# A change to a kernel

A Trainium2 kernel in Tile for eight cores. Each change is traced through the code before it is run; then its result is given, and at the end why.

## The inputs

From the reference program:

~~~python
D_MODEL = 1024
BATCH = 1
SEQ = 256
DEPTH = 2
N_META = 16
BLOCK = 128
N_PAD = BLOCK - N_META
FOX_HEADS = 8
FOX_HEAD_DIM = D_MODEL // 16
FOX_WIDTH = FOX_HEADS * FOX_HEAD_DIM
GLA_HEADS = 4
GLA_WIDTH = D_MODEL // 2
GLA_DV = GLA_WIDTH // GLA_HEADS
GLA_DK = GLA_DV // 2
GLA_KWIDTH = GLA_HEADS * GLA_DK
GLA_GATE_RANK = 16
GLA_GATE_TEMP = 16.0
D_FF = ((8 * D_MODEL // 3 + 127) // 128) * 128
RMS_EPS = 1e-6
SPLIT_SIZES = (FOX_WIDTH, FOX_WIDTH, FOX_WIDTH, FOX_HEADS, GLA_KWIDTH, GLA_KWIDTH, GLA_WIDTH, GLA_GATE_RANK, GLA_WIDTH, D_MODEL, D_MODEL)
N_IN = 3 * FOX_WIDTH + FOX_HEADS + 2 * GLA_KWIDTH + 2 * GLA_WIDTH + GLA_GATE_RANK + 2 * D_MODEL
kernel_name = "hybrid_fox_gla_macaron_meta"
_drawn_inputs = setup_float32
def setup_float32(seed: int = 0) -> dict:
    key = jax.random.key(0)
    ks = jax.random.split(key, 21)
    def nrm(k, shape, scale):
        return jax.random.normal(k, shape, jnp.float32) * scale
    def gain(k):
        return 1.0 + nrm(k, (DEPTH, D_MODEL), 0.02)
    return {
        "x": nrm(ks[0], (BATCH, SEQ, D_MODEL), 1.0),
        "meta_tokens": nrm(ks[1], (N_META, D_MODEL), 1.0),
        "w_in": nrm(ks[2], (DEPTH, D_MODEL, N_IN), D_MODEL ** -0.5),
        "w_alpha_up": nrm(ks[3], (DEPTH, GLA_GATE_RANK, GLA_KWIDTH), GLA_GATE_RANK ** -0.5),
        "b_alpha": nrm(ks[4], (DEPTH, GLA_KWIDTH), 0.1),
        "b_f": 2.0 + nrm(ks[5], (DEPTH, FOX_HEADS), 0.1),
        "g_gla_out": 1.0 + nrm(ks[6], (DEPTH, GLA_WIDTH), 0.02),
        "w_fox_o": nrm(ks[7], (DEPTH, FOX_WIDTH, D_MODEL), FOX_WIDTH ** -0.5),
        "w_gla_o": nrm(ks[8], (DEPTH, GLA_WIDTH, D_MODEL), GLA_WIDTH ** -0.5),
        "w_out": nrm(ks[9], (DEPTH, D_MODEL, D_MODEL), D_MODEL ** -0.5),
        "w_ffn1_gu": nrm(ks[10], (DEPTH, D_MODEL, 2 * D_FF), D_MODEL ** -0.5),
        "w_ffn1_down": nrm(ks[11], (DEPTH, D_FF, D_MODEL), D_FF ** -0.5),
        "w_ffn2_gu": nrm(ks[12], (DEPTH, D_MODEL, 2 * D_FF), D_MODEL ** -0.5),
        "w_ffn2_down": nrm(ks[13], (DEPTH, D_FF, D_MODEL), D_FF ** -0.5),
        "g_pre_ffn1": gain(ks[14]),
        "g_post_ffn1": gain(ks[15]),
        "g_pre_mix": gain(ks[16]),
        "g_post_mix": gain(ks[17]),
        "g_pre_ffn2": gain(ks[18]),
        "g_post_ffn2": gain(ks[19]),
    }
def setup_float32(seed=0):
    import zlib
    import numpy as np
    out = dict(_drawn_inputs(seed))
    spreads = {}
    factors = {'g_gla_out': 3.001, 'g_pre_ffn2': 3.949, 'g_post_ffn2': 5.633, 'b_f': 25.488}
    for name, (base, spread) in spreads.items():
        noise = np.random.default_rng([zlib.crc32(name.encode()), seed]).standard_normal(out[name].shape)
        drawn = base * np.exp(spread * noise) if base else spread * noise
        out[name] = __import__('jax').numpy.asarray(drawn.astype(out[name].dtype))
    for name, factor in factors.items():
        out[name] = (out[name] * factor).astype(out[name].dtype)
    return out
def setup_inputs():
    return {k: jnp.asarray(v).astype(jnp.bfloat16) for k, v in setup_float32(0).items()}
~~~

## The kernel

This version passes the check below. Parts that the changes do not touch are left out, as marked.

~~~python
from concourse import mybir
import concourse.bass as bass
A = mybir.AluOpType
F = mybir.ActivationFunctionType
AX = mybir.AxisListType
BF = mybir.dt.bfloat16
F32 = mybir.dt.float32
G8 = [list(range(8))]
DEPTH = 2
ISSUE = 1.15
CLEAR = 0.4
RATE = 1100.0
CAP = 800.0
LEAD = 0.0
HOP = 0.75
GAPS = {
    ("ACT", "PE"): 0.16, ("DVE", "PE"): 0.09, ("PE", "ACT"): 0.2, ("PE", "DVE"): 0.2,
    ("ACT", "DVE"): 0.14, ("DVE", "ACT"): 0.13,
}
def gap(a, b):
    return GAPS.get((a, b), 0.06 if a == b else 0.14)
SLACK = 0.1
START = {"PE": 2.6, "ACT": 1.5, "DVE": 4.5, "Pool": 6.0}
DM = 1024
DFF = 2816
OFF_FQ, OFF_FK, OFF_FV, OFF_FF = 0, 512, 1024, 1536
OFF_GQ, OFF_GK, OFF_GV, OFF_GA = 1544, 1800, 2056, 2568
OFF_GR, OFF_MA, OFF_MB = 2584, 3096, 4120
NEG = -1.0e30
class Op:
    def __init__(self, eng, dur, reads, writes, emit):
        self.eng, self.dur, self.reads, self.writes, self.emit = eng, dur, reads, writes, emit
        self.wire = 0.0
        self.cols = 0.0
        self.open = set()
        self.preds, self.succs = [], []
        self.banks = sorted({r[0] for r in reads + writes if r[0].startswith("ps")})
def rect(ap):
    size = 2 if ap.dtype == BF else 4
    step, parts = ap.ap[0]
    p0, f0 = divmod(ap.offset, step)
    span = 1 + sum((n - 1) * st for st, n in ap.ap[1:])
    return ap.tensor.name, p0, p0 + parts, f0 * size, (f0 + span) * size
def elems(ap):
    n = 1
    for d in ap.shape[1:]:
        n *= d
    return n
class Plan:
    def __init__(self, nc):
        self.nc = nc
        self.ops = []
        self.seen = {}
        self.ready = {}
        self.loads = []
        self.wire0 = 0.0
        self.lead = 0.0
    def add(self, op):
        for kind, rects in ((False, op.reads), (True, op.writes)):
            for r in rects:
# ... lines 61 to 75 left out
    def place_loads(self, order):
        busy = sorted((op.sent - op.wire, op.sent) for op in order if op.wire)
        t = self.wire0
        for ld in self.loads:
            for a, b in busy:
                if a - CLEAR < t + ld.dur and t < b:
                    t = b
            ld.start = t
            t += ld.dur
            self.ready[ld.name] = t + 1.5
    def plan_all(self):
        for _ in range(4):
            order = self.schedule()
            self.place_loads(order)
        return order
# ... lines 91 to 101 left out
        def earliest(o):
            t = max(o.at, free[o.eng])
            for b in o.banks:
                for eng, end in used.get(b, {}).items():
                    if eng != o.eng:
                        t = max(t, end + gap(eng, o.eng))
            return t
# ... lines 109 to 132 left out
    def __init__(self, name, dur, emit):
        self.name, self.dur, self.emit = name, dur, emit
class Engine:
    def __init__(self, plan, name, real):
        self.plan, self.name, self.real = plan, name, real
    def __getattr__(self, method):
        real = getattr(self.real, method)
# ... lines 140 to 148 left out
            psum = any(a.tensor.name.startswith("ps") for a in aps)
# ... lines 150 to 153 left out
                if not ins[0].tensor.name.startswith("ps"):
# ... lines 155 to 174 left out
    def __init__(self, plan, real):
        self.plan, self.real, self.calls = plan, real, []
    def matmul(self, out, lhsT, rhs, start, stop):
        self.calls.append((out, lhsT, rhs, start, stop))
        if not stop:
            return
        calls, self.calls = self.calls, []
        self.block(calls)
# ... lines 183 to 191 left out
        def emit():
            for o, a, b, st, sp in calls:
                i = self.real.matmul(o, lhsT=a, rhs=b, start=st, stop=sp)
            return i
# ... lines 196 to 198 left out
    def transpose(self, out, in_, ident):
        op = Op("PE", max(0.03, in_.shape[0] * 0.000513), [rect(in_)], [rect(out)], lambda: self.real.transpose(out, in_, ident))
        self.plan.add(op)
class Stream:
    def __init__(self, name, n, off, kt, nch, chunk, tiles):
        self.name = name
        self.n = n
        self.nt = 8 * n
        self.off = off
        self.kt = kt
        self.tiles = tiles
        self.chunk = chunk
        self.nch = nch
SA = Stream("a", 18, 0, 72, 2, 72, [(0, 72), (72, 72)])
SB = Stream("b", 16, 144, 128, 2, 64, [(0, 128)])
STREAMS = [SA, SB]
def input_shard_spec():
    return {
        "w_ffn1_down": (None, ("core_a", "core_b", "hbm"), None),
        "w_ffn2_down": (None, ("core_a", "core_b", "hbm"), None),
        "w_out": (None, ("core_a", "core_b", "hbm"), None),
    }
def kernel(tc, ins, outs):
    nc = tc.nc
    out = outs[0]
    V, S, P, T = nc.vector, nc.scalar, nc.gpsimd, nc.tensor
    S.preload_act_table_set("natural_log_exp_and_others")
    pid = nc.partition_id()
    odd = pid % 2
    head = pid // 2
    with (
        tc.sbuf_pool(name="wt", bufs=1) as wp,
        tc.sbuf_pool(name="const", bufs=1) as cp,
        tc.sbuf_pool(name="xch", bufs=1) as xp,
        tc.sbuf_pool(name="work", bufs=1) as wk,
        tc.psum_pool(name="ps", bufs=1) as pp,
        tc.tile_pool(name="dr", bufs=1, space=bass.MemoryType.DRAM) as dp,
    ):
        banks = {n: [pp.tile([128, 512], F32, name=f"ps{n}{i}") for i in range(4)] for n in "ab"}
        first = (pid + 7) // 8
        xb = cp.tile([16, DM], BF, name="xb")
        xa = cp.tile([18, 2, DM], BF, name="xa")
        gain_names = ["g_pre_ffn1", "g_post_ffn1", "g_pre_mix", "g_post_mix", "g_pre_ffn2", "g_post_ffn2"]
        grow0 = cp.tile([16, 128], BF, name="grow0")
        grow = cp.tile([98, 128], BF, name="grow")
        nc.scalar.dma_start(out=grow0[:], in_=ins[gain_names[0]].rearrange("l (m p) -> (l m) p", p=128))
        nc.sync.dma_start(out=xa[:, 0, :], in_=ins["x"][0, bass.ds(nc.s_assert_within(pid * 18 - first * 16, 0, 110), 18), :])
        nc.scalar.dma_start(out=xa[0:16, 1, :], in_=ins["meta_tokens"][:, :])
        nc.scalar.dma_start(out=xa[16:18, 1, :], in_=ins["x"][0, 0:2, :])
        nc.scalar.dma_start(out=xb[:], in_=ins["x"][0, bass.ds(pid * 16 + 128, 16), :])
        def load_gains():
            for i, gname in enumerate(gain_names):
                nc.sync.dma_start(
                    out=grow[16 * i:16 * i + 16, :],
                    in_=ins[gname].rearrange("l (m p) -> (l m) p", p=128),
                )
            for c0 in (0, 64):
                nc.sync.dma_start(out=grow[96:98, c0:c0 + 64], in_=ins["g_gla_out"][:, bass.ds(pid * 64, 64)])
        onesd = cp.tile([128, 128], BF, name="onesd")
        V.memset(onesd[:], 1.0 / DM)
        onesv = cp.tile([128, 128], BF, name="onesv")
        V.memset(onesv[:], 1.0 / 128)
        onesr = cp.tile([128, 144], BF, name="onesr")
        V.memset(onesr[:], 1.0)
        eps = cp.tile([128, 1], F32, name="eps")
        V.memset(eps[:], 1e-6)
        sgn = cp.tile([128, 1], F32, name="sgn")
        V.memset(sgn[0:64, :], 1.0 / 16)
        V.memset(sgn[64:128, :], -1.0 / 16)
        ident = cp.tile([128, 128], BF, name="ident")
        P.memset(ident[:], 1.0)
        P.affine_select(out=ident[:], in_=ident[:], pattern=[[1, 128]], compare_op=A.is_equal, fill=0.0, base=0, channel_multiplier=-1)
        pick = cp.tile([18, 3, 18], BF, name="pick")
        V.memset(pick[:], 0.0)
        V.tensor_copy(pick[:, 1, :], ident[0:18, 0:18])
        mine = cp.tile([18, 2, 18], BF, name="mine")
        flatpick = pick[:].rearrange("p a j -> p (a j)")
        V.tensor_copy(mine[:].rearrange("p a j -> p (a j)"), flatpick[:, bass.ds(first * 18, 36)])
        wgu, wdn = {}, {}
        wmix, wv, wcomb, wo, small = {}, {}, {}, {}, {}
        early = [4]
        SYNC = mybir.DependencyInfo(mybir.DependencyClass.Sync, mybir.DependencyReason.DATA)
# ... lines 281 to 284 left out
        plan.ready[grow[:].tensor.name] = 13.0
        def load(dst, src, small=False):
            n = dst.shape[0] * elems(dst)
            run = src.shape[-1] * 2
            dur = max(n * 2 / (340e3 if run >= 512 else 180e3), n // src.shape[-1] * 0.00044 if run < 64 else 0.0)
            def emit():
                return nc.sync.dma_start(out=dst, in_=src)
            if early[0] > 0:
                early[0] -= 1
                emit()
                plan.wire0 = max(plan.wire0, arrival[0]) + dur
                arrival[0] = plan.wire0
                plan.ready[dst.tensor.name] = arrival[0] + 1.5
                return
            plan.loads.append(Load(dst.tensor.name, dur, emit))
        def load_ffn(l, f):
            gu = ins[f"w_ffn{f}_gu"][l].rearrange("(k p) c -> p k c", p=128)
            g = wp.tile([128, 8, 384], BF, name=f"wg{l}{f}")
            u = wp.tile([128, 8, 384], BF, name=f"wu{l}{f}")
            d = wp.tile([128, 3, DM], BF, name=f"wd{l}{f}")
            V.memset(g[:, :, 352:384], 0.0)
            V.memset(u[:, :, 352:384], 0.0)
            for w, off in ((g, 0), (u, DFF)):
                for k in (0, 4):
                    load(w[:, k:k + 4, 0:352], gu[:, k:k + 4, bass.ds(pid * 352 + off, 352)])
            dn = ins[f"w_ffn{f}_down"][l]
            load(d[:, 0:2, :], dn[0:256, :].rearrange("(k p) c -> p k c", p=128))
            load(d[0:96, 2, :], dn[256:352, :])
            wgu[l, f] = (g, u)
            wdn[l, f] = d
        def load_mix(l):
            wi = ins["w_in"][l].rearrange("(k p) c -> p k c", p=128)
            w = wp.tile([128, 8, 768], BF, name=f"wm{l}")
            v = wp.tile([128, 8, 192], BF, name=f"wv{l}")
            fc = cp.tile([128, 8, 1], BF, name=f"fc{l}")
            bg = cp.tile([1, 129], BF, name=f"bg{l}")
            al = cp.tile([16, 128], BF, name=f"al{l}")
            V.memset(w[:, :, 144:192], 0.0)
            def ld(dst, off, n):
                load(dst, wi[:, :, bass.ds(off, n)])
            ld(w[:, :, 192:256], pid * 64 + OFF_GR, 64)
            load(w[:, :, 128:144], wi[:, :, OFF_GA:OFF_GA + 16])
            load(fc[:], wi[:, :, bass.ds(pid + OFF_FF, 1)], small=True)
            load(bg[:, 0:1], ins["b_f"][l:l + 1, bass.ds(pid, 1)], small=True)
            for c0 in (0, 64):
                load(al[:, c0:c0 + 64], ins["w_alpha_up"][l][:, bass.ds(head * 64, 64)], small=True)
                load(bg[:, 1 + c0:65 + c0], ins["b_alpha"][l:l + 1, bass.ds(head * 64, 64)], small=True)
            ld(w[:, :, 256:320], pid * 64 + OFF_FQ, 64)
            ld(w[:, :, 320:384], pid * 64 + OFF_FK, 64)
            ld(w[:, :, 384:448], head * 64 + OFF_GQ, 64)
            ld(w[:, :, 448:512], head * 64 + OFF_GK, 64)
            ld(v[:, :, 0:64], pid * 64 + OFF_FV, 64)
            ld(v[:, :, 64:128], pid * 64 - odd * 128 + (64 + OFF_GV), 64)
            ld(v[:, :, 128:192], pid * 64 + OFF_GV, 64)
            for c0, off in ((512, OFF_MA), (640, OFF_MB)):
                for k in (0, 4):
                    load(w[:, k:k + 4, c0:c0 + 128], wi[:, k:k + 4, bass.ds(pid * 128 + off, 128)])
            wc = wp.tile([128, 8, 128], BF, name=f"wc{l}")
            for p0, nm in ((0, "w_fox_o"), (64, "w_gla_o")):
                load(wc[p0:p0 + 64, :, :], ins[nm][l].rearrange("(r p) c -> p r c", p=64)[:, :, bass.ds(pid * 128, 128)])
            o = wp.tile([128, DM], BF, name=f"wo{l}")
            load(o[:], ins["w_out"][l])
            wmix[l], wv[l], wcomb[l], wo[l] = w, v, wc, o
            small[l] = (fc, bg, al)
        for l in range(DEPTH):
            load_ffn(l, 1)
            if l == 0:
                load_gains()
            load_mix(l)
            load_ffn(l, 2)
        gains = cp.tile([128, 98], F32, name="gains")
        ghalf = cp.tile([128, 98], F32, name="ghalf")
        def early_gain():
            gps = banks["b"][2][:].bitcast(BF)[:, 0:16]
            T.transpose(gps, grow0[:], ident[0:16, 0:16])
            V.tensor_copy(gains[:, 0:16], gps)
        def all_gains():
            gps = banks["b"][3][:].bitcast(BF)[:, 0:98]
            T.transpose(gps, grow[:], ident[0:98, 0:98])
            V.tensor_copy(gains[:, 16:98], gps[:, 16:98])
            V.tensor_scalar(ghalf[:, 16:98], gains[:, 16:98], 0.5, None, op0=A.mult)
        def gain(which, l, half=False):
            i = gain_names.index(which)
            src = ghalf if half else gains
            return src[:, 16 * i + 8 * l:16 * i + 8 * l + 8]
        fmask, gmask, bmask = {}, {}, {}
        def make_masks():
            for s in STREAMS:
                for ti, (t0, tn) in enumerate(s.tiles):
                    keys = s.off + t0 + tn
                    m = cp.tile([tn, keys], F32, name=f"fm{s.name}{ti}")
# ... lines 376 to 378 left out
            for s in STREAMS:
                nt_, tn, c = len(s.tiles), s.tiles[0][1], s.chunk
                per = tn // c
                m = cp.tile([tn, nt_, tn], F32, name=f"gm{s.name}")
# ... lines 383 to 388 left out
                gmask[s.name] = m
        hres = {}
        state = {}
        class Work:
            held = {}
            def tile(self, shape, dtype, name, tag):
                if tag not in self.held:
                    self.held[tag] = (wk.tile(shape, dtype, name=tag), list(shape))
                t, was = self.held[tag]
                assert was == list(shape), tag
                return t
        work = Work()
        for s in STREAMS:
            hres[s.name] = cp.tile([128, 8, s.n], F32, name=f"h{s.name}")
        def bcm(ap, s):
            return ap.unsqueeze(2).to_broadcast([128, 8, s.n])
        def bcn(ap, s):
            return ap.unsqueeze(1).to_broadcast([128, 8, s.n])
        def rms(s, sq, bank):
            ps = banks[s.name][bank][:, 256:256 + s.n]
            for m in range(8):
                T.matmul(ps, lhsT=onesd[:], rhs=sq[:, m, :], start=(m == 0), stop=(m == 7))
            return ps
        def rstd(s, ps):
            ln = work.tile([128, s.n], F32, name="ln", tag=f"ln{s.name}")
            S.activation(ln[:], ps, F.Ln, bias=eps[:, 0:1])
            r = work.tile([128, s.n], F32, name="rstd", tag=f"rstd{s.name}")
            S.activation(r[:], ln[:], F.Exp, scale=-0.5)
            return r
        def pre_norm(s, g):
            h = hres[s.name]
            sq = work.tile([128, 8, s.n], BF, name="sq", tag=f"sq{s.name}")
            S.activation(sq[:], h[:], F.Square)
            hg = work.tile([128, 8, s.n], F32, name="hg", tag=f"hg{s.name}")
            V.tensor_tensor(hg[:], h[:], bcm(g, s), A.mult)
            ps = rms(s, sq, 3)
            r = rstd(s, ps)
            hn = work.tile([128, 8, s.n], BF, name="hn", tag=f"hn{s.name}")
            V.tensor_tensor(hn[:], hg[:], bcn(r[:], s), A.mult)
            state["hn", s.name] = hn
        def reduce_norm(s, yr, g):
            h = hres[s.name]
            o = banks[s.name][1][:, 0:s.nt]
            for r in range(8):
                T.matmul(o, lhsT=ident[:], rhs=yr[:, r, :, :], start=(r == 0), stop=(r == 7))
            y = o.rearrange("p (m j) -> p m j", m=8)
            sq = work.tile([128, 8, s.n], BF, name="sq", tag=f"sq{s.name}")
            S.activation(sq[:], y, F.Square)
            yg = work.tile([128, 8, s.n], F32, name="yg", tag=f"yg{s.name}")
            V.tensor_tensor(yg[:], y, bcm(g, s), A.mult)
            ps = rms(s, sq, 2)
            r = rstd(s, ps)
            t = work.tile([128, 8, s.n], F32, name="yt", tag=f"yt{s.name}")
            V.tensor_tensor(t[:], yg[:], bcn(r[:], s), A.mult)
            V.tensor_tensor(h[:], h[:], t[:], A.add)
        def exchange(cc, slot, dst, src, nbytes, **pattern):
            def emit():
                cc.remote_dma_broadcast_einops(dst, src, remote_sem=cc.sems[slot], **pattern)
                cc.wait_inc(cc.sems[slot], 16, acquire=[dst])
            op = Op("Pool", 0.1, [rect(src)], [rect(dst)] if dst.tensor.name.startswith("x") else [], emit)
            op.wire = nbytes / 360e3
            plan.add(op)
        def all_gather(cc, slot, dst, src):
            exchange(cc, slot, dst, src, dst.shape[0] * elems(dst) * 2, repeat="R p m j -> S p R m j")
        def all_to_all(cc, slot, dst, src):
            exchange(cc, slot, dst, src, dst.shape[0] * elems(dst) * 2, rearrange="R p S m j -> S p R m j")
        def out_banks(s, order):
            x, nt = [banks[s.name][i] for i in order], s.nt
            return [x[m // 3][:, m % 3 * nt:(m % 3 + 1) * nt] for m in range(8)]
        def copy_out(s, order, ys):
            for b, (m0, m1) in enumerate(((0, 3), (3, 6), (6, 8))):
                ps = banks[s.name][order[b]]
                src = ps[:, 0:(m1 - m0) * s.nt].rearrange("p (m S j) -> p m S j", S=8, j=s.n)
                dst = ys[:, :, m0:m1, :].rearrange("p S m j -> p m S j")
                if b % 2:
                    V.tensor_copy(dst, src)
                else:
                    S.activation(dst, src, F.Copy)
        def ffn(s, l, f, cc, slots, bufs):
            nt = s.nt
            ev, yr = bufs
            all_gather(cc, slots[0], ev[:], state["hn", s.name][:])
            wg, wu = wgu[l, f]
            b0, b1, b2, b3 = (b[:] for b in banks[s.name])
            g = [b0[:, 0:nt], b2[:, 0:nt], b3[:, 0:nt]]
            u = [b1[:, 0:nt], b1[:, nt:2 * nt], b0[:, nt:2 * nt]]
            def mm(ps, w, j):
                for k in range(8):
                    T.matmul(ps, lhsT=w[:, k, j * 128:(j + 1) * 128], rhs=ev[:, :, k, :], start=(k == 0), stop=(k == 7))
            e = work.tile([128, 3, nt], F32, name="sg_e", tag=f"sge{s.name}")
            o = work.tile([128, 3, nt], F32, name="sg_o", tag=f"sgof{s.name}")
            act = work.tile([128, 3, nt], BF, name="act", tag=f"act{s.name}")
            for j in range(3):
                mm(g[j], wg, j)
                S.activation(e[:, j], g[j], F.Exp, scale=-1.0)
                V.tensor_scalar(e[:, j], e[:, j], 1.0e18, None, op0=A.min)
                S.activation(e[:, j], e[:, j], F.Ln, bias=1.0)
                S.activation(o[:, j], e[:, j], F.Exp, scale=-1.0)
                V.tensor_tensor(o[:, j], o[:, j], g[j], A.mult)
            for j in range(3):
                mm(u[j], wu, j)
            V.tensor_tensor(act[:, 0:2], o[:, 0:2], b1[:, 0:2 * nt].rearrange("p (a t) -> p a t", a=2), A.mult)
            V.tensor_tensor(act[:, 2], o[:, 2], u[2], A.mult)
            wd = wdn[l, f]
            ys = work.tile([128, 8, 8, s.n], BF, name="ys", tag=f"ys{s.name}")
            order = (2, 3, 1)
            tiles = out_banks(s, order)
            def part(js, ms):
                calls = []
                for j in js:
                    kp = 96 if j == 2 else 128
                    for m in ms:
                        calls.append((tiles[m], wd[0:kp, j, m * 128:(m + 1) * 128], act[0:kp, j, :], j == 0 and m % 3 == 0, j == 2 and m in (2, 5, 7)))
                T.block(calls)
            for ms in ((0, 1, 2), (3, 4, 5), (6, 7)):
                part((0, 1), ms)
            for ms in ((0, 1, 2), (3, 4, 5), (6, 7)):
                part((2,), ms)
            copy_out(s, order, ys)
            all_to_all(cc, slots[1], yr[:], ys[:])
            reduce_norm(s, yr, gain(f"g_post_ffn{f}", l, half=True))
        def mixer(s, l, cc, slots, bufs):
            n, nt, c, nm_ = s.n, s.nt, s.chunk, s.name
            X0, X1, X2, X3 = (b[:] for b in banks[nm_])
            ev, ec, yr = bufs
            all_gather(cc, slots[0], ev[:], state["hn", nm_][:])
            w = wmix[l]
            def proj(o, c0):
                for k in range(8):
                    T.matmul(o, lhsT=w[:, k, c0:c0 + 128], rhs=ev[:, :, k, :], start=(k == 0), stop=(k == 7))
            proj(X0[:, 0:nt], 128)
            gr = work.tile([16, nt], BF, name="gr", tag=f"gr{nm_}")
            V.tensor_copy(gr[:], X0[0:16, 0:nt])
            fc, bg, al = small[l]
            for k in range(8):
                T.matmul(X2[:, 0:nt], lhsT=fc[:, k, :].to_broadcast([128, 128]), rhs=ev[:, :, k, :], start=(k == 0), stop=False)
            T.matmul(X2[:, 0:nt], lhsT=bg[0:1, 0:1].to_broadcast([1, 128]), rhs=onesr[0:1, 0:nt], start=False, stop=True)
            za, zf = X2[:, nt:2 * nt], X2[:, 0:nt]
            T.matmul(za, lhsT=al[:], rhs=gr[:], start=True, stop=False)
            T.matmul(za, lhsT=bg[0:1, 1:129], rhs=onesr[0:1, 0:nt], start=False, stop=True)
            flat = work.tile([128, 8, 8, n], BF, name="flat", tag=f"flat{nm_}")
            V.tensor_copy(flat[:].rearrange("p k R j -> p R k j"), ev[:])
            lga = work.tile([128, nt], F32, name="lga", tag=f"lga{nm_}")
            lgf = work.tile([128, nt], F32, name="lgf", tag=f"lgf{nm_}")
            S.activation(lga[:], za, F.Abs)
            proj(X1[:, 0:nt], 256)
            S.activation(lga[:], lga[:], F.Exp, scale=-1.0)
            S.activation(lga[:], lga[:], F.Ln, bias=1.0)
            proj(X1[:, nt:2 * nt], 384)
            S.activation(lgf[:], zf, F.Abs)
            V.scalar_tensor_tensor(lga[:], za, 0.0, lga[:], A.min, A.subtract)
            S.activation(lgf[:], lgf[:], F.Exp, scale=-1.0)
            for ti, (t0, tn) in enumerate(s.tiles):
                for k in range(8):
                    T.matmul(X3[0:tn, ti * 192:(ti + 1) * 192], lhsT=flat[:, k].rearrange("p R j -> p (R j)")[:, t0:t0 + tn], rhs=wv[l][:, k, :], start=(k == 0), stop=(k == 7))
            cum, cb = state["cum", l], state["cb", l]
            def scan(lg, key, dst):
                o = dst[:, s.off:s.off + nt]
                init = 0.0 if s.off == 0 else dst[:, s.off - 1:s.off]
                V.tensor_tensor_scan(o, lg[:], lg[:], init, A.add, A.bypass)
            scan(lga, "a", cb)
            S.activation(lgf[:], lgf[:], F.Ln, bias=1.0)
            nch, mid = s.nch, c // 2
            X = work.tile([128, nch, c], F32, name="X", tag=f"X{nm_}")
            cbv = cb[:, s.off:s.off + nt].rearrange("p (a t) -> p a t", a=nch)
            V.tensor_tensor(X[:], cbv, cbv[:, :, mid:mid + 1].to_broadcast([128, nch, c]), A.subtract)
            qT = work.tile([64, nt], BF, name="qT", tag=f"qT{nm_}")
            S.activation(qT[:], X1[0:64, 0:nt], F.Copy, scale=0.125)
            V.tensor_scalar(X[:], X[:], -640.0, 640.0, op0=A.max, op1=A.min)
            kT = state["kT", l]
            S.activation(kT[:, s.off:s.off + nt], X1[64:128, 0:nt], F.Copy)
            V.scalar_tensor_tensor(lgf[:], zf, 0.0, lgf[:], A.min, A.subtract)
            E = work.tile([128, nt], F32, name="E", tag=f"E{nm_}")
# ... lines 562 to 564 left out
            gd = work.tile([64, nch], F32, name="gd", tag=f"gd{nm_}")
# ... lines 566 to 569 left out
            qt = work.tile([64, nt], BF, name="qt", tag=f"qt{nm_}")
            kt = work.tile([64, nt], BF, name="kt", tag=f"kt{nm_}")
# ... lines 572 to 576 left out
            for ti, (t0, tn) in enumerate(s.tiles):
                keys = s.off + t0 + tn
                c0 = 0 if ti == 0 else s.off + s.tiles[0][1]
                bm = work.tile([tn, keys], F32, name="bm", tag=f"bm{nm_}{ti}")
# ... lines 581 to 593 left out
            ktm = work.tile([c, ntile, 64], BF, name="ktm", tag=f"ktm{nm_}")
            V.tensor_copy(ktm[:], pkt[0:c])
            prs = []
            for ti, (t0, tn) in enumerate(s.tiles):
                keys = s.off + t0 + tn
                ps, bm = sco[ti]
                sb = work.tile([tn, keys], F32, name="sb", tag=f"sb{nm_}{ti}")
                nm = work.tile([tn, 1], F32, name="nm", tag=f"nm{nm_}{ti}")
                V.tensor_tensor_reduce(sb[:], ps, bm[:], -1.0, 3.0e38, A.add, A.min, nm[:])
                pr = work.tile([tn, keys], BF, name="pr", tag=f"pr{nm_}{ti}")
                rs = work.tile([tn, 1], F32, name="rs", tag=f"rs{nm_}{ti}")
# ... lines 605 to 609 left out
            am = work.tile([tn, ntile, tn], BF, name="am", tag=f"am{nm_}")
            V.tensor_tensor(am[:], X1[0:tn, 0:nt].rearrange("p (a t) -> p a t", a=ntile), gmask[nm_][:], A.mult)
            st = work.tile([64, nch, 128], BF, name="st", tag=f"st{nm_}")
            Tm = state.get(("T", l))
            for ch in range(nch):
                if Tm is not None:
                    S.activation(st[:, ch, :], Tm[:], F.Copy, scale=gd[:, ch:ch + 1])
                if ch < nu:
                    u = X3[0:64, ch * 128:(ch + 1) * 128]
                    Tn = work.tile([64, 128], F32, name="Tn", tag=f"Tn{nm_}{ch}{l}")
# ... lines 620 to 633 left out
            ptS = work.tile([128, total, ptw], BF, name="ptS", tag=f"pt{nm_}")
# ... lines 635 to 646 left out
            so = work.tile([128, nt], BF, name="so", tag=f"so{nm_}")
# ... lines 648 to 653 left out
            e = work.tile([128, 3, nt], F32, name="sg_e", tag=f"sge{nm_}")
            sg = work.tile([128, 3, nt], F32, name="sg_o", tag=f"sgom{nm_}")
# ... lines 656 to 659 left out
            comb = work.tile([128, 1, nt], BF, name="comb", tag=f"comb{nm_}")
# ... lines 661 to 667 left out
            rl = work.tile([128, nt], F32, name="rl", tag=f"rl{nm_}")
# ... lines 669 to 671 left out
            S.activation(comb[0:64, 0, :], po, F.Copy)
            V.tensor_copy(so[hi, :], X0[hi, 0:nt])
            S.activation(rl[hi, :], rl[hi, :], F.Exp, scale=-1.0)
            V.scalar_tensor_tensor(so[hi, :], pO[hi], gains[hi, 96 + l:97 + l], so[hi, :], A.mult, A.mult)
            V.tensor_tensor(comb[hi, 0, :], so[hi, :], rl[hi, :], A.mult)
            all_gather(cc, slots[1], ec[:], comb[:])
            for c0, j in ((512, 1), (640, 2)):
                proj(X0[:, j * nt:(j + 1) * nt], c0)
            gv = X0[:, nt:3 * nt].rearrange("p (a t) -> p a t", a=2)
            S.activation(e[:, 1:3], gv, F.Exp, scale=-1.0)
            V.tensor_scalar(e[:, 1:3], e[:, 1:3], 1.0e18, None, op0=A.min)
            S.activation(e[:, 1:3], e[:, 1:3], F.Ln, bias=1.0)
            S.activation(sg[:, 1:3], e[:, 1:3], F.Exp, scale=-1.0)
            for r in range(8):
                T.matmul(X2[:, 0:nt], lhsT=wcomb[l][0:64, r, :], rhs=ec[0:64, r, 0, :], start=(r == 0), stop=(r == 7))
            for r in range(8):
                T.matmul(X3[:, 0:nt], lhsT=wcomb[l][64:128, r, :], rhs=ec[64:128, r, 0, :], start=(r == 0), stop=(r == 7))
            y1 = work.tile([128, nt], F32, name="y1", tag=f"y1{nm_}")
            V.tensor_tensor(y1[:], sg[:, 1, :], X2[:, 0:nt], A.mult)
            y2 = work.tile([128, nt], F32, name="y2", tag=f"y2{nm_}")
            V.tensor_tensor(y2[:], sg[:, 2, :], X3[:, 0:nt], A.mult)
            yb = work.tile([128, nt], BF, name="yb", tag=f"yb{nm_}")
            V.tensor_tensor(yb[:], y1[:], y2[:], A.add)
            ys = work.tile([128, 8, 8, n], BF, name="ys", tag=f"ys{nm_}")
            tiles = out_banks(s, (0, 2, 3))
            for m in range(8):
                T.matmul(tiles[m], lhsT=wo[l][:, m * 128:(m + 1) * 128], rhs=yb[:], start=True, stop=True)
            copy_out(s, (0, 2, 3), ys)
            all_to_all(cc, slots[2], yr[:], ys[:])
            reduce_norm(s, yr, gain("g_post_mix", l))
        def begin(s):
            if s is SA:
                pxv = banks["a"][0][:, 0:144].rearrange("p (m j) -> p m j", m=8)
                for m in range(8):
                    for a in range(2):
                        T.matmul(pxv[:, m, :], lhsT=xa[:, a, m * 128:(m + 1) * 128], rhs=mine[:, a, :], start=(a == 0), stop=(a == 1))
                early_gain()
                V.tensor_copy(hres["a"][:], pxv)
            else:
                ptx = banks["b"][0][:].bitcast(BF)[:, 0:128].rearrange("p (m j) -> p m j", m=8)
                for m in range(8):
                    T.transpose(ptx[:, m, :], xb[:, m * 128:(m + 1) * 128], ident[0:16, 0:16])
                V.tensor_copy(hres["b"][:], ptx)
        for l in range(DEPTH):
            state["cum", l] = cp.tile([128, 272], F32, name=f"cum{l}")
            state["cb", l] = cp.tile([128, 272], F32, name=f"cb{l}")
            state["kT", l] = cp.tile([64, 272], BF, name=f"kT{l}")
            keys = []
            for s in STREAMS:
                for ti, (t0, tn) in enumerate(s.tiles):
                    vt = cp.tile([tn, 192], BF, name=f"v{l}{s.name}{ti}")
                    state["v", l, s.name, ti] = vt
                    keys.append((s.off + t0, tn, vt))
            state["keys", l] = keys
        xbuf = {}
        for s in STREAMS:
            for nm in ("e1", "e2", "y1", "y2"):
                xbuf[nm, s.name] = xp.tile([128, 8, 8, s.n], BF, name=f"x{nm}{s.name}")
            xbuf["c", s.name] = xp.tile([128, 8, 1, s.nt], BF, name=f"xc{s.name}")
        fin = {s.name: dp.tile([s.nt, DM], BF, name=f"fo{s.name}") for s in STREAMS}
        def program(s, cc):
            b = 0 if s is SA else 14
            e1, e2, y1, y2, ec = (xbuf[k, s.name] for k in ("e1", "e2", "y1", "y2", "c"))
            begin(s)
            for l in range(DEPTH):
                pre_norm(s, gain("g_pre_ffn1", l))
                ffn(s, l, 1, cc, (b, b + 1), (e1, y1))
                pre_norm(s, gain("g_pre_mix", l))
                mixer(s, l, cc, (b + 2, b + 3, b + 4), (e2, ec, y2))
                pre_norm(s, gain("g_pre_ffn2", l))
                ffn(s, l, 2, cc, (b + 5, b + 6), (e1, y1))
                b += 7
            hb = work.tile([128, 8, s.n], BF, name="hb", tag=f"hb{s.name}")
            V.tensor_copy(hb[:], hres[s.name][:])
            po = banks[s.name][0][:].bitcast(BF).rearrange("p (m c) -> p m c", m=8)
            for m in range(8):
                T.transpose(po[0:s.n, m, :], hb[:, m, :], ident[:])
            hs = work.tile([s.n, 8 * 128], BF, name="hs", tag=f"hs{s.name}")
            V.tensor_copy(hs[:], po[0:s.n].rearrange("p m c -> p (m c)"))
            fo = fin[s.name]
            slot = 28 + STREAMS.index(s)
            exchange(cc, slot, fo[:], hs[:], s.nt * DM * 2, repeat="R p f -> S (R p) f")
        make_masks()
        V, S, P = Engine(plan, "DVE", nc.vector), Engine(plan, "ACT", nc.scalar), Engine(plan, "Pool", nc.gpsimd)
        T = Tensor(plan, nc.tensor)
        ET = mybir.EngineType
        shared = [b[:] for b in xbuf.values()] + [b[:] for b in fin.values()]
        with tc.collective(replica_groups=G8, shared_outs=shared, sems=30) as cc:
            with tc.manual_schedule(engines={ET.PE, ET.Activation, ET.DVE, ET.Pool}):
                spare = [banks[n][i] for n in "ba" for i in (0, 3)]
                def fill(n, t0, t1, pending):
                    for b in spare:
                        name = b[:].tensor.name
                        if name not in pending and not any(o.start < t1 + 0.4 and t0 < o.start + o.dur + 0.4 for o in touch.get(name, ())):
                            for _ in range(n):
                                nc.tensor.matmul(b[:, 432:512], lhsT=ident[:], rhs=onesr[:, 0:80], start=True, stop=True)
                            return 80 * n
                    return 0
                all_gains()
                for s in STREAMS:
                    plan.lead = LEAD if s is SA else 0.0
                    program(s, cc)
# ... lines 774 to 777 left out
                for op in order:
                    for b in op.banks:
                        if op.eng != "PE":
                            touch.setdefault(b, []).append(op)
                ends = []
                for op in order:
                    if op.eng == "PE":
# ... lines 785 to 787 left out
                        if level < 0 and n > 0:
                            level += fill(n, idle, op.start, pending)
                        level = min(CAP, max(level, -CAP) + op.cols)
                        idle = op.start + op.dur
                        pending = pending - set(op.banks) | op.open
                    while loads and loads[0].start - ISSUE < op.start:
                        i = loads.pop(0).emit()
                        past = [e for e in ends if e[0] <= op.start + 0.3]
                        if past:
                            tc.add_manual_dep(i.ins, max(past, key=lambda e: e[0])[1].ins.name, SYNC, reason="paced")
# ... lines 798 to 803 left out
~~~

## The check

Each version is built for the chip and then run in the instruction-level simulator with its race detector on. The run must end, and the outputs must be finite and agree with the reference within bounds. A version can fail by a data race, a semaphore race, a deadlock, NaN or inf, wrong values, a read of memory that it has not written, or a refusal by the build. The simulator fills memory that was never written with NaN and refuses most reads of bytes that still belong to an earlier tile. Tile gives a tile its slot at its first write; tiles of one tag take their slots in the order in which the code first writes them, while other ready work may be reordered; a deadlock over slots is found when the kernel is built.

## Change 1, to the kernel above

~~~diff
--- before.py
+++ after.py
@@ -256,6 +256,8 @@
                 nc.sync.dma_start(out=grow[96:98, c0:c0 + 64], in_=ins["g_gla_out"][:, bass.ds(pid * 64, 64)])
         onesd = cp.tile([128, 128], BF, name="onesd")
         V.memset(onesd[:], 1.0 / DM)
+        ones2d = cp.tile([128, 128], BF, name="ones2d")
+        V.memset(ones2d[:], 2.0 / DM)
         onesv = cp.tile([128, 128], BF, name="onesv")
         V.memset(onesv[:], 1.0 / 128)
         onesr = cp.tile([128, 144], BF, name="onesr")
@@ -316,7 +318,6 @@
             wi = ins["w_in"][l].rearrange("(k p) c -> p k c", p=128)
             w = wp.tile([128, 8, 768], BF, name=f"wm{l}")
             v = wp.tile([128, 8, 192], BF, name=f"wv{l}")
-            fc = cp.tile([128, 8, 1], BF, name=f"fc{l}")
             bg = cp.tile([1, 129], BF, name=f"bg{l}")
             al = cp.tile([16, 128], BF, name=f"al{l}")
             V.memset(w[:, :, 144:192], 0.0)
@@ -324,7 +325,7 @@
                 load(dst, wi[:, :, bass.ds(off, n)])
             ld(w[:, :, 192:256], pid * 64 + OFF_GR, 64)
             load(w[:, :, 128:144], wi[:, :, OFF_GA:OFF_GA + 16])
-            load(fc[:], wi[:, :, bass.ds(pid + OFF_FF, 1)], small=True)
+            load(w[:, :, 160:161], wi[:, :, bass.ds(pid + OFF_FF, 1)])
             load(bg[:, 0:1], ins["b_f"][l:l + 1, bass.ds(pid, 1)], small=True)
             for c0 in (0, 64):
                 load(al[:, c0:c0 + 64], ins["w_alpha_up"][l][:, bass.ds(head * 64, 64)], small=True)
@@ -345,7 +346,7 @@
             o = wp.tile([128, DM], BF, name=f"wo{l}")
             load(o[:], ins["w_out"][l])
             wmix[l], wv[l], wcomb[l], wo[l] = w, v, wc, o
-            small[l] = (fc, bg, al)
+            small[l] = (bg, al)
         for l in range(DEPTH):
             load_ffn(l, 1)
             if l == 0:
@@ -354,6 +355,14 @@
             load_ffn(l, 2)
         gains = cp.tile([128, 98], F32, name="gains")
         ghalf = cp.tile([128, 98], F32, name="ghalf")
+        gsq = cp.tile([128, DEPTH, 3, 8], BF, name="gsq")
+        gpair = cp.tile([128, DEPTH, 3, 8], F32, name="gpair")
+        def steps(l):
+            return (
+                ("g_post_ffn1", True, "g_pre_mix", l),
+                ("g_post_mix", False, "g_pre_ffn2", l),
+                ("g_post_ffn2", True, "g_pre_ffn1", l + 1),
+            )
         def early_gain():
             gps = banks["b"][2][:].bitcast(BF)[:, 0:16]
             T.transpose(gps, grow0[:], ident[0:16, 0:16])
@@ -363,6 +372,12 @@
             T.transpose(gps, grow[:], ident[0:98, 0:98])
             V.tensor_copy(gains[:, 16:98], gps[:, 16:98])
             V.tensor_scalar(ghalf[:, 16:98], gains[:, 16:98], 0.5, None, op0=A.mult)
+            for l in range(DEPTH):
+                for i, (post, half, pre, ln) in enumerate(steps(l)):
+                    g = gain(post, l, half)
+                    V.scalar_tensor_tensor(gsq[:, l, i, :], g, 1.0 / DM, g, A.mult, A.mult)
+                    if ln < DEPTH:
+                        V.tensor_tensor(gpair[:, l, i, :], g, gain(pre, ln), A.mult)
         def gain(which, l, half=False):
             i = gain_names.index(which)
             src = ghalf if half else gains
@@ -404,43 +419,88 @@
             return ap.unsqueeze(2).to_broadcast([128, 8, s.n])
         def bcn(ap, s):
             return ap.unsqueeze(1).to_broadcast([128, 8, s.n])
-        def rms(s, sq, bank):
-            ps = banks[s.name][bank][:, 256:256 + s.n]
+        def total(s, lhs, x, bank, at):
+            ps = banks[s.name][bank][:, at:at + s.n]
             for m in range(8):
-                T.matmul(ps, lhsT=onesd[:], rhs=sq[:, m, :], start=(m == 0), stop=(m == 7))
+                T.matmul(ps, lhsT=lhs(m), rhs=x[:, m, :], start=(m == 0), stop=(m == 7))
             return ps
-        def rstd(s, ps):
-            ln = work.tile([128, s.n], F32, name="ln", tag=f"ln{s.name}")
-            S.activation(ln[:], ps, F.Ln, bias=eps[:, 0:1])
-            r = work.tile([128, s.n], F32, name="rstd", tag=f"rstd{s.name}")
+        def small_tile(s, name):
+            return work.tile([128, s.n], F32, name=name, tag=f"{name}{s.name}")
+        def wide_tile(s, name, dtype=F32):
+            return work.tile([128, 8, s.n], dtype, name=name, tag=f"{name}{s.name}")
+        def rstd(s, x, name):
+            ln, r = small_tile(s, "ln" + name), small_tile(s, "r" + name)
+            S.activation(ln[:], x, F.Ln, bias=eps[:, 0:1])
             S.activation(r[:], ln[:], F.Exp, scale=-0.5)
             return r
-        def pre_norm(s, g):
+        def ready_for(s, l, i):
             h = hres[s.name]
-            sq = work.tile([128, 8, s.n], BF, name="sq", tag=f"sq{s.name}")
+            post, half, pre, ln = steps(l)[i]
+            if ln == DEPTH:
+                return
+            hp = wide_tile(s, "hp")
+            V.tensor_tensor(hp[:], h[:], bcm(gain(post, l, half), s), A.mult)
+            hq = wide_tile(s, "hq")
+            V.tensor_tensor(hq[:], h[:], bcm(gain(pre, ln), s), A.mult)
+        def first_norm(s, g):
+            h = hres[s.name]
+            sq = wide_tile(s, "sq", BF)
             S.activation(sq[:], h[:], F.Square)
-            hg = work.tile([128, 8, s.n], F32, name="hg", tag=f"hg{s.name}")
+            hg = wide_tile(s, "hg")
             V.tensor_tensor(hg[:], h[:], bcm(g, s), A.mult)
-            ps = rms(s, sq, 3)
-            r = rstd(s, ps)
-            hn = work.tile([128, 8, s.n], BF, name="hn", tag=f"hn{s.name}")
+            ps = total(s, lambda m: onesd[:], sq, 3, 256)
+            r = rstd(s, ps, "b")
+            hn = wide_tile(s, "hn", BF)
             V.tensor_tensor(hn[:], hg[:], bcn(r[:], s), A.mult)
             state["hn", s.name] = hn
-        def reduce_norm(s, yr, g):
+            mean = work.tile([128, s.n], F32, name="mean", tag=f"mean0{s.name}")
+            V.tensor_copy(mean[:], ps)
+            state["mean", s.name] = mean
+        def reduce_norm(s, yr, l, i):
             h = hres[s.name]
+            post, half, pre, ln = steps(l)[i]
             o = banks[s.name][1][:, 0:s.nt]
             for r in range(8):
                 T.matmul(o, lhsT=ident[:], rhs=yr[:, r, :, :], start=(r == 0), stop=(r == 7))
             y = o.rearrange("p (m j) -> p m j", m=8)
-            sq = work.tile([128, 8, s.n], BF, name="sq", tag=f"sq{s.name}")
+            sq = wide_tile(s, "sq", BF)
             S.activation(sq[:], y, F.Square)
-            yg = work.tile([128, 8, s.n], F32, name="yg", tag=f"yg{s.name}")
-            V.tensor_tensor(yg[:], y, bcm(g, s), A.mult)
-            ps = rms(s, sq, 2)
-            r = rstd(s, ps)
-            t = work.tile([128, 8, s.n], F32, name="yt", tag=f"yt{s.name}")
-            V.tensor_tensor(t[:], yg[:], bcn(r[:], s), A.mult)
-            V.tensor_tensor(h[:], h[:], t[:], A.add)
+            s1 = total(s, lambda m: onesd[:], sq, 2, 256)
+            yg = wide_tile(s, "yg")
+            if ln == DEPTH:
+                V.tensor_tensor(yg[:], y, bcm(gain(post, l, half), s), A.mult)
+                r1 = rstd(s, s1, "a")
+                V.tensor_tensor(yg[:], yg[:], bcn(r1[:], s), A.mult)
+                hb = wide_tile(s, "hn", BF)
+                V.tensor_tensor(hb[:], h[:], yg[:], A.add)
+                state["hb", s.name] = hb
+                return
+            hp, hq = wide_tile(s, "hp"), wide_tile(s, "hq")
+            hy = wide_tile(s, "hy", BF)
+            V.tensor_tensor(hy[:], y, hp[:], A.mult)
+            s2 = total(s, lambda m: ones2d[:], hy, 3, 256)
+            s3 = total(s, lambda m: gsq[:, l, i, m:m + 1].to_broadcast([128, 128]), sq, 3, 288)
+            r1 = rstd(s, s1, "a")
+            hg = wide_tile(s, "hg")
+            V.tensor_tensor(hg[:], y, bcm(gpair[:, l, i, :], s), A.mult)
+            V.tensor_tensor(yg[:], y, bcm(gain(post, l, half), s), A.mult)
+            t = small_tile(s, "tm")
+            mean = work.tile([128, s.n], F32, name="mean", tag=f"mean{(3 * l + i + 1) % 2}{s.name}")
+            V.tensor_tensor(t[:], r1[:], s3, A.mult)
+            V.tensor_tensor(t[:], t[:], s2, A.add)
+            V.tensor_tensor(t[:], t[:], r1[:], A.mult)
+            V.tensor_tensor(t[:], t[:], state["mean", s.name][:], A.add)
+            V.tensor_scalar(mean[:], t[:], 0.0, None, op0=A.max)
+            state["mean", s.name] = mean
+            r2 = rstd(s, mean[:], "b")
+            V.tensor_tensor(hg[:], hg[:], bcn(r1[:], s), A.mult)
+            V.tensor_tensor(hg[:], hg[:], hq[:], A.add)
+            hn = wide_tile(s, "hn", BF)
+            V.tensor_tensor(hn[:], hg[:], bcn(r2[:], s), A.mult)
+            state["hn", s.name] = hn
+            V.tensor_tensor(yg[:], yg[:], bcn(r1[:], s), A.mult)
+            V.tensor_tensor(h[:], h[:], yg[:], A.add)
+            ready_for(s, l + (i + 1) // 3, (i + 1) % 3)
         def exchange(cc, slot, dst, src, nbytes, **pattern):
             def emit():
                 cc.remote_dma_broadcast_einops(dst, src, remote_sem=cc.sems[slot], **pattern)
@@ -506,7 +566,7 @@
                 part((2,), ms)
             copy_out(s, order, ys)
             all_to_all(cc, slots[1], yr[:], ys[:])
-            reduce_norm(s, yr, gain(f"g_post_ffn{f}", l, half=True))
+            reduce_norm(s, yr, l, 2 * f - 2)
         def mixer(s, l, cc, slots, bufs):
             n, nt, c, nm_ = s.n, s.nt, s.chunk, s.name
             X0, X1, X2, X3 = (b[:] for b in banks[nm_])
@@ -517,15 +577,17 @@
                 for k in range(8):
                     T.matmul(o, lhsT=w[:, k, c0:c0 + 128], rhs=ev[:, :, k, :], start=(k == 0), stop=(k == 7))
             proj(X0[:, 0:nt], 128)
-            gr = work.tile([16, nt], BF, name="gr", tag=f"gr{nm_}")
-            V.tensor_copy(gr[:], X0[0:16, 0:nt])
-            fc, bg, al = small[l]
-            for k in range(8):
-                T.matmul(X2[:, 0:nt], lhsT=fc[:, k, :].to_broadcast([128, 128]), rhs=ev[:, :, k, :], start=(k == 0), stop=False)
-            T.matmul(X2[:, 0:nt], lhsT=bg[0:1, 0:1].to_broadcast([1, 128]), rhs=onesr[0:1, 0:nt], start=False, stop=True)
-            za, zf = X2[:, nt:2 * nt], X2[:, 0:nt]
-            T.matmul(za, lhsT=al[:], rhs=gr[:], start=True, stop=False)
+            gr = work.tile([33, nt], BF, name="gr", tag=f"gr{nm_}")
+            V.tensor_copy(gr[:], X0[0:33, 0:nt])
+            rest = work.tile([33, nt], BF, name="rest", tag=f"rest{nm_}")
+            V.tensor_tensor(rest[32:33, :], X0[32:33, 0:nt], gr[32:33, :], A.subtract)
+            bg, al = small[l]
+            za, zf = X2[:, nt:2 * nt], X0[:, nt:2 * nt]
+            T.matmul(za, lhsT=al[0:16, :], rhs=gr[0:16, :], start=True, stop=False)
             T.matmul(za, lhsT=bg[0:1, 1:129], rhs=onesr[0:1, 0:nt], start=False, stop=True)
+            T.matmul(zf, lhsT=onesr[32:33, 0:128], rhs=gr[32:33, :], start=True, stop=False)
+            T.matmul(zf, lhsT=bg[0:1, 0:1].to_broadcast([1, 128]), rhs=onesr[0:1, 0:nt], start=False, stop=False)
+            T.matmul(zf, lhsT=onesr[32:33, 0:128], rhs=rest[32:33, :], start=False, stop=True)
             flat = work.tile([128, 8, 8, n], BF, name="flat", tag=f"flat{nm_}")
             V.tensor_copy(flat[:].rearrange("p k R j -> p R k j"), ev[:])
             lga = work.tile([128, nt], F32, name="lga", tag=f"lga{nm_}")
@@ -698,7 +760,7 @@
                 T.matmul(tiles[m], lhsT=wo[l][:, m * 128:(m + 1) * 128], rhs=yb[:], start=True, stop=True)
             copy_out(s, (0, 2, 3), ys)
             all_to_all(cc, slots[2], yr[:], ys[:])
-            reduce_norm(s, yr, gain("g_post_mix", l))
+            reduce_norm(s, yr, l, 1)
         def begin(s):
             if s is SA:
                 pxv = banks["a"][0][:, 0:144].rearrange("p (m j) -> p m j", m=8)
@@ -706,6 +768,7 @@
                     for a in range(2):
                         T.matmul(pxv[:, m, :], lhsT=xa[:, a, m * 128:(m + 1) * 128], rhs=mine[:, a, :], start=(a == 0), stop=(a == 1))
                 early_gain()
+                all_gains()
                 V.tensor_copy(hres["a"][:], pxv)
             else:
                 ptx = banks["b"][0][:].bitcast(BF)[:, 0:128].rearrange("p (m j) -> p m j", m=8)
@@ -733,16 +796,14 @@
             b = 0 if s is SA else 14
             e1, e2, y1, y2, ec = (xbuf[k, s.name] for k in ("e1", "e2", "y1", "y2", "c"))
             begin(s)
+            first_norm(s, gain("g_pre_ffn1", 0))
+            ready_for(s, 0, 0)
             for l in range(DEPTH):
-                pre_norm(s, gain("g_pre_ffn1", l))
                 ffn(s, l, 1, cc, (b, b + 1), (e1, y1))
-                pre_norm(s, gain("g_pre_mix", l))
                 mixer(s, l, cc, (b + 2, b + 3, b + 4), (e2, ec, y2))
-                pre_norm(s, gain("g_pre_ffn2", l))
                 ffn(s, l, 2, cc, (b + 5, b + 6), (e1, y1))
                 b += 7
-            hb = work.tile([128, 8, s.n], BF, name="hb", tag=f"hb{s.name}")
-            V.tensor_copy(hb[:], hres[s.name][:])
+            hb = state["hb", s.name]
             po = banks[s.name][0][:].bitcast(BF).rearrange("p (m c) -> p m c", m=8)
             for m in range(8):
                 T.transpose(po[0:s.n, m, :], hb[:, m, :], ident[:])
@@ -767,7 +828,6 @@
                                 nc.tensor.matmul(b[:, 432:512], lhsT=ident[:], rhs=onesr[:, 0:80], start=True, stop=True)
                             return 80 * n
                     return 0
-                all_gains()
                 for s in STREAMS:
                     plan.lead = LEAD if s is SA else 0.0
                     program(s, cc)
~~~

### Trace

1. Hunks in order.
 - `ones2d`: new [128,128] BF constant 2/DM.
 - `load_mix`: `fc` is dropped. Its column now loads to `w[:, :, 160:161]`. `small[l]` becomes `(bg, al)`.
 - `gsq` (BF) and `gpair` (F32), with `steps`, filled in `all_gains`.
 - `rms`/`pre_norm` become `total`, `first_norm`, `ready_for` and a new `reduce_norm`. New tags are hp, hq, hy, tm, mean0/1, lna/lnb, ra/rb. Bank 3 is used at columns 256 and 288, bank 2 at 256.
 - `ffn` and `mixer` pass (l, i) to `reduce_norm`.
 - Mixer gate: `gr` grows to 33 rows, `rest` is new, and `zf` moves from bank X2 to `X0[:, nt:2*nt]`.
 - `all_gains` moves into `begin(SA)`. `program` drops `pre_norm` and takes `hb` from state.

2. `ones2d` is written by `V.memset` before `V` is rebound to the planner, as `onesd` is. All 128x128 elements are filled, and it serves as a [128,128] stationary operand.

3. Weight column: does the memset of 144:192 destroy column 160? `V.memset(w[:, :, 144:192], 0.0)` precedes `load(w[:, :, 160:161], ...)` in the program, and Tile tracks overlapping writes to one tile, so the DMA lands second. `proj(X0[:, 0:nt], 128)` uses columns 128 to 255, hence column 160 becomes output partition 32. Columns 128:144 give partitions 0 to 15, and 192:256 give 64 to 127. Partition 32 is the forget logit.

4. Gains: is each byte written before it is read? `early_gain` writes gains 0:16 and `all_gains` writes 16:98, with `ghalf` 16:98.
 - For l=0, `steps` reads ghalf at 16:24, gains at 32+8, 48, 64, ghalf at 80, and `gain("g_pre_ffn1", 1)` = gains 8:16, which `early_gain` wrote.
 - For l=1, i=2, ln=2, so `gpair` is skipped and never read, because `reduce_norm` returns early.
 - `gsq` has one immediate and two SBUF inputs on the vector engine, which is legal. Names resolve: `gain` is defined after `all_gains` but before any call.

5. Norm algebra: is the carried mean right? With h' = h + r1·g·y, mean(h'²) = mean + r1·(2/DM)Σ g·h·y + r1²·Σ g²y²/DM. `s2` has `ones2d` over `hy = y*hp` with hp = h·g. `s3` has gsq = g²/DM over y². Then t = (r1·s3 + s2)·r1 + mean, which matches. `hn = (y·gpair·r1 + hq)·r2` matches the old normalised product. The bf16 roundings of `hy` and `gsq` are small relative errors, and `A.max` with 0 keeps the Ln argument positive with eps.

6. Mean slots: index (3l+i+1)%2 gives 1, 0, 1 for l=0 and 0, 1 for l=1. The first is mean0, so no step writes the tile it reads. The final step (l=1, i=2) uses none.

7. `ready_for`: calls are (0,0), (0,1), (0,2), (1,0), (1,1) and (1,2). The last returns at ln==2, and `reduce_norm` then takes the branch without hp and hq. Every hp/hq read has a prior write. `hb` reuses tag `hn` with the same shape and dtype.

8. PSUM in the norm: `s2` occupies columns 256:274 and `s3` 288:306 of bank 3, for n=18. Does the start of `s3` hurt `s2`? The `s2` group has stopped, and the start flag clears bits, not data. Each vector instruction there has one PSUM input: `r1*s3`, `t+s2`, `y*hp`. Bank 1 carries y while banks 2 and 3 carry sums, so no open groups share a bank.

9. Gate operands: `gr[32:33, :]` and `onesr[32:33, 0:128]` both start at partition 32, an allowed row position. `gr` rows 0 to 32 are written by one copy from `X0[0:33, 0:nt]`; `rest` row 32 is written by the subtract, with one PSUM and one SBUF input. Rows 0 to 31 of `rest` are not read. The value is sound: hi + residual restores the logit.

10. X0 sharing: `zf` at columns 144:288 starts a group in the bank whose columns 0:144 hold the gate. Data survives a start flag, and `proj` has stopped. The gate is still read later by `so`. How the left-out lines use X0 is not visible (`add`, `block` and `schedule` are partly left out).

11. The `zf` group itself has three matmuls:
 - `lhsT=onesr[32:33, 0:128], rhs=gr[32:33, :]`, start True: contraction rows 32 to 32, row tile 32.
 - `lhsT=bg[0:1, 0:1].to_broadcast([1, 128])`, `rhs=onesr[0:1, 0:nt]`: row tile 0.
 - `onesr[32:33]` with `rest[32:33]`: row tile 32 again.
 
 All three write `X0[:, 144:288]`: bank X0, quadrants 0 to 3, 144 fp32 columns for SA (128 for SB).

12. Does anything order these writes? `Tensor.matmul` collects calls until `stop`, and `emit` issues them in a bare loop `for o, a, b, st, sp in calls`, adjacent on one engine. The Trainium skill (TensorE) states that matmuls on different row groups run concurrently, starting about 4 ns apart. The Trainium skill (PSUM) states that different row tiles may not access one bank at the same time, that software must synchronise them, and that such writes raise the collision error at 4 or more columns. For same-bank pairs of TensorE instructions Tile gives only queue order, which it says is not enough across row tiles. At 144 columns the second starts while the first streams, so the bank is hit from two row tiles.

13. Could the old code show this is harmless? The old X2 group put 128-row matmuls before the one on `bg[0:1]`; a full-array tile includes row group 0, so no disjoint row tiles existed. The output combination splits rows 0:64 into X2 and rows 64:128 into X3, one bank per row tile. The `za` group is rows 0 to 15 and then row 0, both row tile 0, in X2. After `za` (X2, row 0) comes `zf` (X0, row 32), in different banks. Only the `zf` group mixes row tiles in one bank.

14. Removed waits: the dropped `fc` had only its own load and readers. `pre_norm` is gone. `exchange` semaphores and slot counts (b to b+6, 28, 29) are untouched.

15. Weighing: the norms, gains and column move close by the lines above. The remaining fault is the three-matmul `zf` accumulation alternating row tiles 32, 0, 32 into bank X0 with nothing between them. It stands on every schedule, in both streams and both layers, and would be met first in the first mixer. The forecast is a PSUM access conflict; the residual doubt is whether the simulator flags row-tile concurrency for single-row matmuls.

Verdict before the run: it fails with a data race (chance of passing: 30 in 100).

### Result

The version failed with a data race.

~~~text
concourse.bass_interp.WorkerRaceCondition: Worker process crashed during simulation: 1 (exit code 1), 2 (exit code 1), 3 (exit code 1), 4 (exit code 1), 6 (exit code 1), 8 (exit code 1)
Worker 1 raised bass_rust.PsumBankConflict: PSUM bank conflict (core 0): PE WRITE(psa0_119) and the earlier PE WRITE(psa0_119) both use PSUM bank 0, partitions 0-31, and nothing orders them: the earlier instruction is PE instruction #874 and engine PE is only synchronized with PE instructions through #836. PSUM collision: two Tensor Engine matmuls from different row tiles (stationary operands at SBUF partitions 32 and 0, tiling mode 32x128) write the same PSUM bank quadrant (partitions 0-127 and 0-127) without ordering. The PE array runs different row tiles of one tiling mode concurrently; on  [cut]
Prior Instruction I-986 :  PE Matmult wait:S[DVE_88]>=98 out=[dt.float32@psa0_119_set+144:[[512, 128], [1, 144]]] in=[dt.bfloat16@gra_308_set+4608:[[144, 1], [1, 144]], dt.bfloat16@onesr_169_set+4608:[[144, 1], [1, 128]]] start_tensor_calc=True stop_tensor_calc=False tile_size=(32, 128) tile_position=(32, 0) ldweights=False  layer=timed_kernel
Current Instruction I-987 :  PE Matmult out=[dt.float32@psa0_119_set+144:[[512, 128], [1, 144]]] in=[dt.bfloat16@onesr_169_set:[[144, 1], [1, 144]], dt.bfloat16@bg0_203_set:[[129, 1], [0, 128]]] start_tensor_calc=False stop_tensor_calc=False tile_size=(32, 128) tile_position=(0, 0) ldweights=False  layer=timed_kernel
Prior Instruction Traceback:
File "kernel.py", line 858, in kernel
i = op.emit()
File "kernel.py", line 194, in emit
i = self.real.matmul(o, lhsT=a, rhs=b, start=st, stop=sp)
~~~

## Trying a fix

Steps 11 and 12 found it: I-986 (`gr[32:33, :]`, tile position (32, 0)) and I-987 (`bg[0:1, 0:1]`, position (0, 0)) both write `psa0_119`, columns 144 to 287. PE instruction #874 is unordered because PE is synchronized only through #836. The `zf` bias needs row tile 32.

~~~diff
--- before.py
+++ after.py
@@ -319,5 +319,5 @@
             w = wp.tile([128, 8, 768], BF, name=f"wm{l}")
             v = wp.tile([128, 8, 192], BF, name=f"wv{l}")
-            bg = cp.tile([1, 129], BF, name=f"bg{l}")
+            bg = cp.tile([33, 129], BF, name=f"bg{l}")
             al = cp.tile([16, 128], BF, name=f"al{l}")
             V.memset(w[:, :, 144:192], 0.0)
@@ -327,8 +327,8 @@
             load(w[:, :, 128:144], wi[:, :, OFF_GA:OFF_GA + 16])
             load(w[:, :, 160:161], wi[:, :, bass.ds(pid + OFF_FF, 1)])
-            load(bg[:, 0:1], ins["b_f"][l:l + 1, bass.ds(pid, 1)], small=True)
+            load(bg[32:33, 0:1], ins["b_f"][l:l + 1, bass.ds(pid, 1)], small=True)
             for c0 in (0, 64):
                 load(al[:, c0:c0 + 64], ins["w_alpha_up"][l][:, bass.ds(head * 64, 64)], small=True)
-                load(bg[:, 1 + c0:65 + c0], ins["b_alpha"][l:l + 1, bass.ds(head * 64, 64)], small=True)
+                load(bg[0:1, 1 + c0:65 + c0], ins["b_alpha"][l:l + 1, bass.ds(head * 64, 64)], small=True)
             ld(w[:, :, 256:320], pid * 64 + OFF_FQ, 64)
             ld(w[:, :, 320:384], pid * 64 + OFF_FK, 64)
@@ -587,5 +587,5 @@
             T.matmul(za, lhsT=bg[0:1, 1:129], rhs=onesr[0:1, 0:nt], start=False, stop=True)
             T.matmul(zf, lhsT=onesr[32:33, 0:128], rhs=gr[32:33, :], start=True, stop=False)
-            T.matmul(zf, lhsT=bg[0:1, 0:1].to_broadcast([1, 128]), rhs=onesr[0:1, 0:nt], start=False, stop=False)
+            T.matmul(zf, lhsT=bg[32:33, 0:1].to_broadcast([1, 128]), rhs=onesr[32:33, 0:nt], start=False, stop=False)
             T.matmul(zf, lhsT=onesr[32:33, 0:128], rhs=rest[32:33, :], start=False, stop=True)
             flat = work.tile([128, 8, 8, n], BF, name="flat", tag=f"flat{nm_}")
~~~

All three `zf` matmuls now take their operands from partition 32, so one row tile writes the bank in queue order. The `za` group stays in row tile 0 and in X2. `bg` still takes 258 bytes per partition, and its unwritten cells are never read. The remaining risk is a second fault the crash hid: a later write to X0 in left-out lines, or the reworked norm's values. The values recount correctly, so a pass is likely. Chance of passing: 80 in 100.

The patched version passed the check.

The pass confirms that a bias at partition 32, in the row tile of the other two `zf` matmuls, cures the fault; the patched version was not run on a chip. No wait is added, and no part of the change is given up. Both streams share the patched line, and no printed group elsewhere needs mending. That nothing reads the unwritten `bg` cells holds in printed lines. No run tested the norm hunks alone.

## Why change 1 failed

The deciding rule is in the Trainium skill (PSUM): two row tiles of one tiling mode may not write one bank and quadrant unordered, and queue order does not separate them. Before the change, `fc[:, k, :]` spanned all 128 rows, so the one-row bias matmul after it was no second row tile of the same mode. A chip would be harmed too: that page reports error 1004 at four or more fp32 columns per matmul.

The trace in hindsight. Steps 11 and 12 decided it and hold: the first pair of matmuls in the `zf` group is the pair that the detector reported.

The doubt in step 15, whether the simulator flags single-row matmuls, is settled: it does. Step 13 rightly clears the old X2 group.

Steps 4 to 8, on the gains and the norm, are backed by the patched version's pass as a whole, not by a run of their own. Step 10 left other uses of X0 open; that pass showed no conflict there, though the left-out lines stay unread.

To carry over. When a matmul gets operands at a new start partition, check that every small-contraction matmul of the same tiling mode writing that PSUM bank and quadrant uses the same row tile or is ordered against it by a wait or an explicit drain, because queue order does not separate row tiles.
